# Final-norm row output: all row turns moved after the last FFN, three PSUM bank pairs, reordered row statistics

A Trainium2 kernel in raw Bass, reviewed for correctness before it was run.

## The reference

~~~python
import math
import jax, jax.numpy as jnp
from jax import lax
import numpy as np
D_MODEL = 1024
BATCH = 1
SEQ = 512
DEPTH = 2
DEC_BATCH = 8
DEC_SEQ = 16
PAST_LEN = 128
CHUNK = 64
N_EVEN = (DEPTH + 1) // 2
N_ODD = DEPTH // 2
N_HEADS = 8
N_KV_HEADS = 2
Q_PER_KV = N_HEADS // N_KV_HEADS
HEAD_DIM = 64
ATTN_WIDTH = N_HEADS * HEAD_DIM
KV_WIDTH = N_KV_HEADS * HEAD_DIM
WINDOW = 128
WINDOW_CHUNKS = WINDOW // CHUNK
N_BUCKETS = 32
MAX_DISTANCE = 128
CONV_WIDTH = D_MODEL // 2
CONV_K = 3
IN_WIDTH = ATTN_WIDTH + 2 * KV_WIDTH + 3 * CONV_WIDTH
MIX_WIDTH = ATTN_WIDTH + CONV_WIDTH
SPLIT_POINTS = (ATTN_WIDTH, ATTN_WIDTH + KV_WIDTH, ATTN_WIDTH + 2 * KV_WIDTH,
                ATTN_WIDTH + 2 * KV_WIDTH + CONV_WIDTH, ATTN_WIDTH + 2 * KV_WIDTH + 2 * CONV_WIDTH)
POOL_SIZES = (2, 4, 8, 16)
POOL_GROUPS = len(POOL_SIZES)
POOL_GROUP = D_MODEL // POOL_GROUPS
POOL_MAX = max(POOL_SIZES)
D_FF = 2816
EPS = 1e-6
NEG = -1e30
kernel_name = "hybrid_streaming_encoder_step"
def rms_norm(x, g):
    xf = x.astype(jnp.float32)
    y = xf * lax.rsqrt(jnp.mean(xf * xf, axis=-1, keepdims=True) + EPS)
    return (y * g.astype(jnp.float32)).astype(x.dtype)
def swiglu(h, w_gate, w_up, w_down):
    return (jax.nn.silu(h @ w_gate) * (h @ w_up)) @ w_down
def rel_bucket(rel):
    half = N_BUCKETS // 2
    ret = jnp.where(rel > 0, half, 0)
    n = jnp.abs(rel)
    max_exact = half // 2
    nf = jnp.maximum(n, 1).astype(jnp.float32)
    large = max_exact + (jnp.log(nf / max_exact) / math.log(MAX_DISTANCE / max_exact)
                         * (half - max_exact)).astype(jnp.int32)
    large = jnp.minimum(large, half - 1)
    return ret + jnp.where(n < max_exact, n, large)
def rel_bias(q_pos, k_pos, table):
    b = rel_bucket(k_pos[None, :] - q_pos[:, None])
    bias = jnp.take(table, b, axis=0).astype(jnp.float32)
    return jnp.transpose(bias, (2, 0, 1)).reshape(N_KV_HEADS, Q_PER_KV, q_pos.shape[0], k_pos.shape[0])
def attend(q, k, v, bias, key_valid, sinks):
    s = jnp.einsum('bnqhgd,bnkhd->bnhgqk', q, k).astype(jnp.float32) * (HEAD_DIM ** -0.5) + bias
    if key_valid is not None:
        s = jnp.where(key_valid[None, :, None, None, None, :], s, NEG)
    sink = sinks.astype(jnp.float32).reshape(N_KV_HEADS, Q_PER_KV)[:, :, None, None]
    m = jnp.maximum(jnp.max(s, axis=-1, keepdims=True), sink)
    p = jnp.exp(s - m)
    w = p / (jnp.sum(p, axis=-1, keepdims=True) + jnp.exp(sink - m))
    return jnp.einsum('bnhgqk,bnkhd->bnqhgd', w.astype(v.dtype), v)
def attn_prompt(q, k, v, sinks, table):
    B, S = q.shape[:2]
    nc = S // CHUNK
    kb_len = WINDOW + CHUNK
    qb = q.reshape(B, nc, CHUNK, N_KV_HEADS, Q_PER_KV, HEAD_DIM)
    def band(t):
        tp = jnp.pad(t, ((0, 0), (WINDOW, 0), (0, 0), (0, 0)))
        tp = tp.reshape(B, nc + WINDOW_CHUNKS, CHUNK, N_KV_HEADS, HEAD_DIM)
        return jnp.concatenate([tp[:, j:j + nc] for j in range(WINDOW_CHUNKS + 1)], axis=2)
    offs = jnp.arange(kb_len) - WINDOW
    bias = rel_bias(jnp.arange(CHUNK), offs, table)
    k_pos = jnp.arange(nc)[:, None] * CHUNK + offs[None, :]
    out = attend(qb, band(k), band(v), bias, k_pos >= 0, sinks)
    return out.reshape(B, S, ATTN_WIDTH)
def attn_sample(q, k, v, ck, cv, t0, sinks, table):
    B, T = q.shape[:2]
    kk = jnp.concatenate([ck, k], axis=1)
    vv = jnp.concatenate([cv, v], axis=1)
    q_pos = t0 + jnp.arange(T)
    k_pos = t0 - ck.shape[1] + jnp.arange(kk.shape[1])
    bias = rel_bias(q_pos, k_pos, table)
    out = attend(q[:, None], kk[:, None], vv[:, None], bias, None, sinks)
    return out.reshape(B, T, ATTN_WIDTH)
def short_conv(u, hist, w):
    T = u.shape[1]
    up = jnp.concatenate([hist, u], axis=1)
    y = sum(w[j] * up[:, j:j + T] for j in range(CONV_K))
    return y, up[:, -(CONV_K - 1):]
def pool_mix(h, hist, t0, w_pool, scale):
    B, T, _ = h.shape
    lh = hist.shape[1]
    hp = jnp.concatenate([hist, h], axis=1)
    cs = jnp.pad(jnp.cumsum(hp.astype(jnp.float32), axis=1), ((0, 0), (1, 0), (0, 0)))
    t = jnp.arange(T)
    end = lh + 1 + t
    hf = h.astype(jnp.float32)
    diffs = []
    for g, w in enumerate(POOL_SIZES):
        sl = slice(g * POOL_GROUP, (g + 1) * POOL_GROUP)
        cnt = jnp.minimum(t0 + t + 1, w)
        csg = cs[..., sl]
        mean = (jnp.take(csg, end, axis=1) - jnp.take(csg, end - cnt, axis=1)) / cnt[:, None].astype(jnp.float32)
        diffs.append(mean - hf[..., sl])
    d = jnp.stack(diffs, axis=2).astype(h.dtype)
    y = jnp.einsum('btgc,gce->btge', d, w_pool).reshape(B, T, D_MODEL) * scale
    return y, hp[:, -(POOL_MAX - 1):]
def trunk(x, cache_k, cache_v, cache_conv, cache_pool, t0, norm_g, ffn_w_gate, ffn_w_up, ffn_w_down,
          mix_w_in, mix_w_out, conv_w, attn_sinks, rel_bias_table, pool_w, pool_scale, final_norm_g):
    first = cache_k is None
    B, T = x.shape[:2]
    new_k, new_v, new_conv, new_pool = [], [], [], []
    for layer in range(DEPTH):
        x = x + 0.5 * swiglu(rms_norm(x, norm_g[layer, 0]), ffn_w_gate[layer, 0], ffn_w_up[layer, 0], ffn_w_down[layer, 0])
        h = rms_norm(x, norm_g[layer, 1])
        if layer % 2 == 0:
            e = layer // 2
            q, k, v, bg, cg, xi = jnp.split(h @ mix_w_in[e], SPLIT_POINTS, axis=-1)
            q = q.reshape(B, T, N_KV_HEADS, Q_PER_KV, HEAD_DIM)
            k = k.reshape(B, T, N_KV_HEADS, HEAD_DIM)
            v = v.reshape(B, T, N_KV_HEADS, HEAD_DIM)
            if first:
                a = attn_prompt(q, k, v, attn_sinks[e], rel_bias_table)
                keep = min(WINDOW, T)
                new_k.append(k[:, -keep:])
                new_v.append(v[:, -keep:])
                hist = jnp.zeros((B, CONV_K - 1, CONV_WIDTH), h.dtype)
            else:
                a = attn_sample(q, k, v, cache_k[e], cache_v[e], t0, attn_sinks[e], rel_bias_table)
                new_k.append(k)
                new_v.append(v)
                hist = cache_conv[e]
            c, conv_state = short_conv(cg * xi, hist, conv_w[e])
            new_conv.append(conv_state)
            x = x + jnp.concatenate([a, bg * c], axis=-1) @ mix_w_out[e]
        else:
            o = layer // 2
            hist = jnp.zeros((B, 0, D_MODEL), h.dtype) if first else cache_pool[o]
            p, pool_state = pool_mix(h, hist, t0, pool_w[o], pool_scale[o])
            new_pool.append(pool_state)
            x = x + p
        x = x + 0.5 * swiglu(rms_norm(x, norm_g[layer, 2]), ffn_w_gate[layer, 1], ffn_w_up[layer, 1], ffn_w_down[layer, 1])
    return (rms_norm(x, final_norm_g), jnp.stack(new_k), jnp.stack(new_v), jnp.stack(new_conv), jnp.stack(new_pool))
def setup_inputs(seed: int = 0) -> dict:
    key = jax.random.key(seed)
    ks = jax.random.split(key, 20)
    f32 = jnp.float32
    def nrm(k, shape, s):
        return s * jax.random.normal(k, shape, f32)
    lc = min(WINDOW, PAST_LEN)
    return {
        "x_prompt": nrm(ks[0], (BATCH, SEQ, D_MODEL), 1.0),
        "x_sample": nrm(ks[1], (DEC_BATCH, DEC_SEQ, D_MODEL), 1.0),
        "cache_attn_k": nrm(ks[2], (N_EVEN, DEC_BATCH, lc, N_KV_HEADS, HEAD_DIM), 1.0),
        "cache_attn_v": nrm(ks[3], (N_EVEN, DEC_BATCH, lc, N_KV_HEADS, HEAD_DIM), 1.0),
        "cache_conv": nrm(ks[4], (N_EVEN, DEC_BATCH, CONV_K - 1, CONV_WIDTH), 1.0),
        "cache_pool": nrm(ks[5], (N_ODD, DEC_BATCH, POOL_MAX - 1, D_MODEL), 1.0),
        "norm_g": 1.0 + nrm(ks[6], (DEPTH, 3, D_MODEL), 0.05),
        "ffn_w_gate": nrm(ks[7], (DEPTH, 2, D_MODEL, D_FF), D_MODEL ** -0.5),
        "ffn_w_up": nrm(ks[8], (DEPTH, 2, D_MODEL, D_FF), D_MODEL ** -0.5),
        "ffn_w_down": nrm(ks[9], (DEPTH, 2, D_FF, D_MODEL), D_FF ** -0.5),
        "mix_w_in": nrm(ks[10], (N_EVEN, D_MODEL, IN_WIDTH), D_MODEL ** -0.5),
        "mix_w_out": nrm(ks[11], (N_EVEN, MIX_WIDTH, D_MODEL), MIX_WIDTH ** -0.5),
        "conv_w": nrm(ks[12], (N_EVEN, CONV_K, CONV_WIDTH), CONV_K ** -0.5),
        "attn_sinks": nrm(ks[13], (N_EVEN, N_HEADS), 0.5),
        "rel_bias_table": nrm(ks[14], (N_BUCKETS, N_HEADS), 0.5),
        "pool_w": nrm(ks[15], (N_ODD, POOL_GROUPS, POOL_GROUP, POOL_GROUP), POOL_GROUP ** -0.5),
        "pool_scale": 1.0 + nrm(ks[16], (N_ODD, D_MODEL), 0.1),
        "final_norm_g": 1.0 + nrm(ks[17], (D_MODEL,), 0.05),
    }
def reference(x_prompt, x_sample, cache_attn_k, cache_attn_v, cache_conv, cache_pool, norm_g, ffn_w_gate, ffn_w_up,
              ffn_w_down, mix_w_in, mix_w_out, conv_w, attn_sinks, rel_bias_table, pool_w, pool_scale, final_norm_g):
    y_prompt, k_p, v_p, conv_p, pool_p = trunk(
        x_prompt, None, None, None, None, 0, norm_g, ffn_w_gate, ffn_w_up, ffn_w_down,
        mix_w_in, mix_w_out, conv_w, attn_sinks, rel_bias_table, pool_w, pool_scale, final_norm_g)
    y_sample, k_s, v_s, conv_s, pool_s = trunk(
        x_sample, cache_attn_k, cache_attn_v, cache_conv, cache_pool, PAST_LEN, norm_g, ffn_w_gate, ffn_w_up, ffn_w_down,
        mix_w_in, mix_w_out, conv_w, attn_sinks, rel_bias_table, pool_w, pool_scale, final_norm_g)
    return (y_prompt, y_sample, k_p, v_p, conv_p, pool_p, k_s, v_s, conv_s, pool_s)
_drawn_inputs = setup_inputs
def setup_inputs(seed=0):
    import zlib
    import numpy as np
    out = dict(_drawn_inputs(seed))
    spreads = {}
    factors = {'attn_sinks': 35.656, 'rel_bias_table': 2.917}
    for name, (base, spread) in spreads.items():
        noise = np.random.default_rng([zlib.crc32(name.encode()), seed]).standard_normal(out[name].shape)
        drawn = base * np.exp(spread * noise) if base else spread * noise
        out[name] = __import__('jax').numpy.asarray(drawn.astype(out[name].dtype))
    for name, factor in factors.items():
        out[name] = (out[name] * factor).astype(out[name].dtype)
    return out
~~~

## The kernel before

This version passed the check below.

Parts that the change does not touch are left out, as marked.

~~~python
from contextlib import ExitStack
import numpy as np
import concourse.bass as bass
from concourse import mybir
F32 = mybir.dt.float32
F32R = mybir.dt.float32r
ACT = mybir.ActivationFunctionType
ALU = mybir.AluOpType
AX = mybir.AxisListType
P = 128
D_MODEL, D_FF = 1024, 2816
SEQ, STREAMS, T_NEW = 512, 8, 16
TOKENS = SEQ + STREAMS * T_NEW
HALF = TOKENS // 2
KT = D_MODEL // P
FT = D_FF // P
GROUPS = (4, 6, 6, 6)
PLAIN = GROUPS[0]
FAST = FT - PLAIN
SLOTS = 6
NEXT_TILES = {(0, 3): (0, 0), (1, 3): (0, 1), (2, 3): (1, 0), (3, 1): (1, 1)}
FIRST_CHUNKS = [sum(GROUPS[:g]) for g in range(len(GROUPS))]
assert sum(GROUPS) == FT and max(GROUPS) == SLOTS
CHUNK, WINDOW, HD = 64, 128, 64
NCHUNK = SEQ // CHUNK
PAST = 128
EPS = 1e-6
SCALE = HD ** -0.5
POOL_SIZES = (2, 4, 8, 16)
HIST = 15
BAND = 2 * P + 32
NBUCKETS = 32
LINE = 256
CONV_T = 4
IN_CHUNK = {"ffn0": 0, "mix": 22, "ffn1": 31, "ffn2": 53, "pool": 75, "ffn3": 76}
SPLIT_CHUNK = {"ffn0": 0, "mix": 4, "ffn1": 13, "ffn2": 17, "pool": 21, "ffn3": 22}
IN_UNIT = {"ffn0": 0, "mix": 8, "ffn1": 26, "ffn2": 34, "ffn3": 42}
OUT_UNIT = {"ffn0": 0, "mix": 64, "ffn1": 80, "ffn2": 144, "pool": 208, "ffn3": 224}
OUT_CHUNK = {"ffn0": 0, "mix": 32, "ffn1": 40, "ffn2": 72, "ffn3": 104}
OUT_LANDED = {"ffn0": (0, 16), "mix": (256, 48), "ffn1": (448, 16), "ffn2": (704, 16), "ffn3": (960, 16)}
FFN_INDEX = {"ffn0": 0, "ffn1": 1, "ffn2": 2, "ffn3": 3}
NORM = {"ffn0": 0, "mix": 1, "ffn1": 2, "ffn2": 3, "pool": 4, "ffn3": 5, "end": 6}
SPLIT_NORM = {0: 0, 1: 1, 2: 2, 3: 3, 5: 4}
ROWS_NORM = {4: 0, 6: 1}
FFN_PHASE = ("ffn0", "ffn1", "ffn2", "ffn3")
AFTER = {"ffn0": "mix", "mix": "ffn1", "ffn1": "ffn2", "ffn2": "pool", "pool": "ffn3", "ffn3": "end"}
V_REST, V_SCALE, V_CONV, V_ROWS = 48, 56, 64, 76
WARM = (14, 5, 4)
MIX_CHUNKS = [("kv", 0), ("q", 0), ("q", 1), ("conv", 0), ("conv", 1), ("conv", 2), ("conv", 3), ("gate", 0), ("gate", 1)]
PAIRED = [(a, h) for i in range(4) for h in (0, 1) for a in (2 * i, 2 * i + 1)]
HALVES = [(a, h) for h in (0, 1) for a in range(8)]
MIX_UNITS = [(0, 0), (0, 1)] + [(2 * i + 1 + a, h) for i in range(4) for h in (0, 1) for a in (0, 1)]
ATTN_UNITS = NCHUNK + STREAMS // 2
ROW_TURNS = [(0, 0, P), (1, 0, P), (2, 0, P // 2), (2, P // 2, P), (3, 0, P), (4, 0, P)]
ATTN_FROM = 3
# ... lines 56 to 91 left out
def build(nc, ins, outs):
# ... lines 93 to 97 left out
    line_dram = nc.dram_tensor("bias_lines", (8, CHUNK, LINE), F32, kind="Internal").ap()
    with ExitStack() as stack:
        keep = stack.enter_context
        def sbuf(name, shape, dt=F32):
            return keep(nc.sbuf_tensor(name, shape, dt))
# ... lines 103 to 111 left out
        XG_HI, XG_LO, W_HI, W_LO = (base + 20480 + i for i in (0, 20480, 40960, 57344))
# ... lines 113 to 123 left out
        A_HI, A_LO = arena + 24832, arena + 24832 + 20480
        OUT_HI = arena + 68352 + 2560
        OUT_LO = OUT_HI + 8192
# ... lines 127 to 134 left out
        HID_HI, HID_LO = arena + 36864, arena + 52224
# ... lines 136 to 188 left out
        psum = keep(nc.psum_tensor("psum", [P, 8, 512], F32))
        def sem(name):
            return keep(nc.semaphore(name))
# ... lines 192 to 202 left out
        gate_scaled, silu_done, hidden_done, hidden_hi, hidden_lo = (
            sem("gate_scaled"), sem("silu_done"), sem("hidden_done"), sem("hidden_hi"), sem("hidden_lo"))
        out_mm, x_updated = sem("out_mm"), sem("x_updated")
        sq_done, ss_done, xg_hi_done, xg_lo_done = sem("sq_done"), sem("ss_done"), sem("xg_hi_done"), sem("xg_lo_done")
        rms_done = sem("rms_done")
# ... lines 208 to 219 left out
        branch_done, branch_hi, branch_lo = sem("branch_done"), sem("branch_hi"), sem("branch_lo")
        tail_turned, tail_copied = sem("tail_turned"), sem("tail_copied")
        scores_mm, scores_biased, max_done, exp_done = sem("scores_mm"), sem("scores_biased"), sem("max_done"), sem("exp_done")
        max_found, ident_cleared = sem("max_found"), sem("ident_cleared")
        inv_done, probs_done, probs_turned, probs_copied = sem("inv_done"), sem("probs_done"), sem("probs_turned"), sem("probs_copied")
        values_mm, attn_hi, attn_lo = sem("values_mm"), sem("attn_hi"), sem("attn_lo")
        sum_done, fast_hi, fast_split = sem("sum_done"), sem("fast_hi"), sem("fast_split")
        prod_mm, p1_done, evac_done, gate_done = sem("prod_mm"), sem("p1_done"), sem("evac_done"), sem("gate_done")
        block_made, block_hi, block_lo = sem("block_made"), sem("block_hi"), sem("block_lo")
        band_mm, band_hi, band_lo = sem("band_mm"), sem("band_hi"), sem("band_lo")
        xg_done, row_sums_mm, row_rms_done, row_rstd_done = sem("xg_done"), sem("row_sums_mm"), sem("row_rms_done"), sem("row_rstd_done")
        rows_turned, rows_left, rows_right = sem("rows_turned"), sem("rows_left"), sem("rows_right")
        kv_stored, conv_stored, rows_stored = sem("kv_stored"), sem("conv_stored"), sem("rows_stored")
        def cols(half, lo=0, hi=HALF):
            return slice(half * HALF + lo, half * HALF + hi)
        def turn_bank(i):
            return (4, 5, 2, 3)[i % 4] if i < KT else 4 + i % 2
        def in_bank(phase, u):
            return 2 * (u % 3) if phase == "ffn0" else 2 * (u % 2)
        def out_banks(g, i):
            return 2 if (g, i) == (3, 3) else 4
        def rows_pair(r, i):
            return 0 if r == 0 and i >= 3 else i % 2
        def row_stats(part):
            return [(slice(0, P), slice(0, 2)), (slice(0, 64), slice(2, 3))] if part == 0 else [(slice(0, P), slice(2, 5))]
        def sums_bank(r, part):
            return 0 if (r, part) == (0, 1) else 6
        def sq(i):
            return t1[:, i]
        def attn_views(t, a):
            if t < NCHUNK:
                dst = a[:, 0:4, t * CHUNK:(t + 1) * CHUNK].rearrange("p (a g) q -> p a g q", a=2)
                return [(dst, psum[:, 7, 256:512].rearrange("p (a g q) -> p a g q", a=2, g=2))]
            s = 2 * (t - NCHUNK)
            views = []
            for kv in range(2):
                r = slice(64 * kv, 64 * kv + 64)
                dst = a[r, 0:4, SEQ + s * T_NEW:SEQ + (s + 2) * T_NEW].rearrange("p j (s t) -> p s j t", s=2)
                src = psum[r, 7, 256:512].rearrange("p (s n) -> p s n", s=2)[:, :, 64 * kv:64 * kv + 64]
                views.append((dst, src.rearrange("p s (j t) -> p s j t", j=4)))
            return views
        def conv_views(j, half, tap):
            if half == 0:
                return [(conv_y[:, j, 0:HALF], u_p[:, j % 2, tap:tap + HALF])]
            return [(conv_y[:, j, HALF:SEQ], u_p[:, j % 2, HALF + tap:SEQ + tap]),
# ... lines 265 to 283 left out
        PRODUCTS = ["B11", "B21", "T2", "T3", "T1", "T4", "B22"]
        PRODUCT_BANK = [0, 1, 2, 3, 6, 7, 5]
        BLOCKS = ["T3", "T2", "B11", "B21", "T1", "T4", "B22"]
# ... lines 287 to 290 left out
        MADE = {"B11": 1, "B21": 2, "B12": 3, "B22": 4, "T3": 5, "T1": 6, "T2": 7, "T4": 8}
        block = keep(nc.Block())
        @block.sync
        def _(sp):
# ... lines 295 to 356 left out
            def pool_then_ffn3():
                load_pool()
                load_ffn_in("ffn3", 1, 1, 0)
            def load_x(tile, rows, columns, piece):
                rows, columns = slice(*rows), slice(*columns)
# ... lines 362 to 380 left out
            load_ffn("ffn1", 0, 1, lambda: start_ffn_in("ffn2", 1, 0), lambda: start_ffn_out("ffn2", 1, 0))
            load_ffn("ffn2", 1, 0, pool_then_ffn3, lambda: start_ffn_out("ffn3", 1, 1))
            load_ffn_in("ffn3", 1, 1, 1)
            load_ffn("ffn3", 1, 1, lambda: None, lambda: None)
            for tile in range(5):
                turns = 6 + (1, 2, 4, 5, 6)[tile]
# ... lines 387 to 395 left out
        def _(pe):
# ... lines 397 to 402 left out
                pe.matmul(psum[:, 6 + half, 0:HALF], mean_w[:], ss[:, half], start=True, stop=True).then_inc(mean_mm, 1)
            def start_factor(part):
                pe.wait_ge(factors_done, part + 1)
                at = 0
                for tile, lo, hi in (((0, 0, P), (1, 0, P), (2, 0, 64)), ((2, 64, P), (3, 0, P), (4, 0, P)))[part]:
                    last = pe.matmul(psum[:, 6 + part, at:at + hi - lo], mean_w[lo:hi], factors[lo:hi, tile, lo:hi], start=True, stop=True)
                    at += hi - lo
                last.then_inc(mean_mm, 1)
            def row_sums(r, part):
                m = NORM[("pool", "end")[r]]
                wait(pe, ss_done, 16 * (m - 1) + (16 if part else 14))
                tokens = [(0, 0, P), (1, 0, P), (2, 0, P // 2)] if part == 0 else [(2, 0, P), (3, 0, P), (4, 0, P)]
                for tile, lo, hi in tokens:
                    last = pe.matmul(psum[lo:hi, sums_bank(r, part), tile:tile + 1],
                                     ss[:].rearrange("p a t -> p (a t)")[:, tile * P + lo:tile * P + hi],
                                     mean_w[:, 0:1], start=True, stop=True)
                last.then_inc(row_sums_mm, 1)
            def turn_rows(r, i):
                tile, _, hi = ROW_TURNS[i]
                wait(pe, xg_done, 16 * r + (14 if i < 3 else 15))
                if r == 0 and i == 3:
                    pe.wait_ge(row_rms_done, 2)
                before = i if r == 0 and i >= 3 else i - 1
                wait(pe, rows_left, 6 * r + before)
                wait(pe, rows_right, 6 * r + before)
                for d in range(KT):
                    if i == 3 and d == KT - 1:
                        pe.wait_ge(xg_done, 16 * (r + 1))
                    last = pe.transpose(psum[0:hi, 2 * rows_pair(r, i) + d // 4, (d % 4) * P:(d % 4 + 1) * P],
                                        xg[:, d, tile * P:tile * P + hi], ident[:, :])
                last.then_inc(rows_turned, 1)
            def turn_x(i):
                half, d = i // 8, i % 8
                wait(pe, xg_lo_done, i - (3 if i < KT else 1))
                wait(pe, x_ready, i - (3 if i < KT else 1))
                at = 0
                for tile, lo, hi in (((0, 0, 128), (1, 0, 128), (2, 0, 64)), ((2, 64, 128), (3, 0, 128), (4, 0, 128)))[half]:
                    last = pe.transpose(psum[:, turn_bank(i), at:at + hi - lo], x_nat[lo:hi, tile, d * P:d * P + P], ident[lo:hi, lo:hi])
                    at += hi - lo
                last.then_inc(x_turned, 1)
            def first_unit():
                for k in range(KT):
                    if 1 <= k < 5:
                        turn_x(k + 3)
                    pe.wait_ge(xg_lo_done, k + 1)
# ... lines 448 to 492 left out
            def out_unit(c, d, group_k, v, half, weights, moving, before_k=lambda k: None, banks=2):
                wait(pe, out_split, c + 1)
                wait(pe, x_updated, v - banks + 1)
                for k in range(group_k):
                    before_k(k)
# ... lines 498 to 506 left out
            def fast_in(s, fresh, used):
                for p, (b, bank) in enumerate(zip(PRODUCTS, PRODUCT_BANK)):
# ... lines 509 to 516 left out
                    if p >= 4:
                        wait(pe, x_updated, used)
                    part(bank, p, b)
            def ffn(phase, index):
                m = NORM[phase]
                after = AFTER[phase]
                for pair in range(PLAIN // 2):
                    for q, (j, half) in enumerate(((0, 0), (1, 0), (0, 1), (1, 1))):
                        f = 2 * pair + j
                        if pair == 0 and j == 0 and index:
                            xg_ready(m, half)
                            norm_mean(m, half)
                        if pair == 0 and index == 3 and q == 1:
                            pe.wait_ge(x_updated, OUT_UNIT["ffn3"])
                        if (index, pair, q) == (0, 0, 0):
                            first_unit()
                            continue
                        in_unit(SPLIT_CHUNK[phase] + f, (IN_CHUNK[phase] + f) % 2, in_bank(phase, 4 * pair + q), IN_UNIT[phase] + 4 * pair + q, half,
                                between_first(4 * pair + q) if index == 0 else None, 1 if index else 2)
                for g, gk in enumerate(GROUPS):
                    f0 = sum(GROUPS[:g])
                    for f in range(f0, f0 + gk) if g else ():
                        fast_in(fast_chunk(index, f), index if f == PLAIN else None, OUT_UNIT[phase] + 16 * g)
                    hidden = 44 * index + 2 * (f0 + gk)
                    rows = ROWS_NORM.get(NORM[after]) if g == 3 else None
                    for i in range(4):
                        for q, (j, half) in enumerate(out_order(g, i)):
                            turning = rows is not None and (i, q) == (3, 3)
                            if turning:
                                row_sums(rows, 0)
                                turn_rows(rows, 0)
                                turn_rows(rows, 1)
                            def before_k(k):
                                if i == 0 and j == 0 and k == 0:
                                    pe.wait_ge(hidden_lo, hidden - 2 if half == 0 else hidden)
                                if g and i == 0 and (j, half) == (0, 0) and k == gk - 1:
                                    pe.wait_ge(hidden_lo, hidden - 1)
                                if g and i == 0 and (j, half) == (1, 0) and k == 0:
                                    pe.wait_ge(evac_done, 7 * fast_chunk(index, f0 + gk - 1) + 7)
                                if turning and k == gk - 2:
                                    turn_rows(rows, 2)
                            out_unit(OUT_CHUNK[phase] + 8 * g + 2 * i + j, j, gk, OUT_UNIT[phase] + 16 * g + 4 * i + q, half,
                                     (f_out_hi, f_out_lo), (f_hi, f_lo), before_k, out_banks(g, i))
            pe.wait_ge(mean_ready, 1)
            def keep_busy(n):
                for _ in range(n):
                    pe.matmul(psum[:, 1, 0:P], mean_w[:], mean_w[:], start=True, stop=True)
            keep_busy(WARM[0])
            pe.wait_ge(pool_ready, 1)
            pe.wait_ge(norm_landed, 16)
            pe.transpose(psum[:, 7, 0:V_REST], norm_nat[:, :], ident[0:V_REST, 0:V_REST]).then_inc(vec_turned, 1)
            pe.wait_ge(start_landed[0], 16 * 3)
            turn_x(0)
            turn_x(1)
            keep_busy(WARM[1])
            pe.wait_ge(start_landed[1], 16 * 3)
            turn_x(2)
            turn_x(3)
            keep_busy(WARM[2])
            pe.wait_ge(start_landed[2], 16 * 3)
            pe.wait_ge(dve_ready, 1)
            ffn("ffn0", 0)
# ... lines 579 to 686 left out
            for p, (d, half) in enumerate(PAIRED):
                if p in (0, 2):
                    pe.wait_ge(branch_lo, 4 + 4 * half)
                    pe.wait_ge(attn_lo, ATTN_UNITS)
                out_unit(OUT_CHUNK["mix"] + d, d, 8, OUT_UNIT["mix"] + p, half, (out_hi, out_lo), (a_hi, a_lo))
            ffn("ffn1", 1)
            ffn("ffn2", 2)
            def band(i):
# ... lines 695 to 700 left out
                if i == 2:
                    pe.wait_ge(x_updated, OUT_UNIT["pool"])
                if i == KT:
                    pe.wait_ge(rows_left, 6)
# ... lines 705 to 718 left out
            def pool_product(p):
                half, d = p // KT, p % KT
                g, n = d // 2, IN_CHUNK["pool"]
                if p == 0:
                    pe.wait_ge(in_split, 2 * SPLIT_CHUNK["pool"] + 2)
                wait(pe, x_updated, OUT_UNIT["pool"] + p - 1)
                pe.wait_ge(band_lo, KT * half + 2 * g + 2)
                for k in range(2):
                    block_at = (g * 2 + k) * 2 + d % 2
                    last = product(psum[:, 2 + p % 2, 0:HALF], in_hi[:, n % 2, block_at // 8, block_at % 8],
                                   in_lo[:, n % 2, block_at // 8, block_at % 8],
                                   a_hi[:, g * 2 + k, cols(half)], a_lo[:, g * 2 + k, cols(half)], k == 0, k == 1)
                last.then_inc(out_mm, 1)
            for i in range(2 * KT + 3):
                if i == 3:
                    row_sums(0, 1)
                if i in (4, 5, 6):
                    turn_rows(0, i - 1)
                if i < 2 * KT:
                    band(i)
                if i >= 3:
                    pool_product(i - 3)
            ffn("ffn3", 3)
            turn_rows(1, 3)
            row_sums(1, 1)
            turn_rows(1, 4)
            turn_rows(1, 5)
        @block.scalar
        def _(act):
            def rms(m, half):
                act.wait_ge(mean_mm, 2 * SPLIT_NORM[m] + half + 1)
                act.activation(rstd[:, half], psum[:, 6 + half, 0:HALF], ACT.Sqrt, bias=eps[:, 0:1]).then_inc(rms_done, 1)
            def row_rms(r, part):
                act.wait_ge(row_sums_mm, 2 * r + part + 1)
                bank = sums_bank(r, part)
                for rows, c in row_stats(part):
                    last = act.activation(row_rstd[rows, c], psum[rows, bank, c], ACT.Sqrt, bias=eps[rows, 0:1])
                last.then_inc(row_rms_done, 1)
            def rows_out(r, i):
                tile, lo, hi = ROW_TURNS[i]
                act.wait_ge(rows_turned, 6 * r + i + 1)
                act.wait_ge(row_rstd_done, 2 * (r + 1) + (1 if i < 3 else 2))
                act.activation((h_rows, y_nat)[r][lo:hi, tile, 0:512], psum[lo:hi, 2 * rows_pair(r, i)], ACT.Copy,
                               scale=row_rstd[lo:hi, tile:tile + 1]).then_inc(rows_left, 1)
            def square(i, tile, lo, hi, b):
                columns = slice(0, D_MODEL) if b is None else slice(512 * b, 512 * b + 512)
                wait(act, squared, i - 1)
                act.activation(squares[lo:hi, i % 2, columns], x_nat[lo:hi, tile, columns], ACT.Square,
                               accum_out=sq_sums[lo:hi, b or 0, tile:tile + 1]).then_inc(squared, 1)
# ... lines 768 to 792 left out
            def toward_norm(m, p, d, half, v):
                act.wait_ge(x_updated, v + 1)
                wait(act, ss_done, 16 * (m - 1) + p - 1)
                act.activation(sq(p % 2), x[:, d, cols(half)], ACT.Square).then_inc(sq_done, 1)
# ... lines 797 to 859 left out
            def ffn(phase, index):
# ... lines 861 to 884 left out
                for g, gk in enumerate(GROUPS):
                    f0 = sum(GROUPS[:g])
                    for f in range(f0, f0 + gk) if g else ():
                        s, i = fast_chunk(index, f), f - f0
                        u = 44 * index + 2 * f
                        if i > 0:
                            gate_high(s - 1)
                            weights_late(index, f)
                        act.wait_ge(prod_mm, 7 * s + 1)
                        wait(act, evac_done, 7 * s - 5)
                        act.activation(p1[:, :], psum[:, 0, 0:HALF], ACT.Copy).then_inc(p1_done, 1)
                        if i > 0:
                            hidden_split(i - 1, 1, u, 0)
                        act.wait_ge(evac_done, 7 * s + 1)
                        act.activation(t1[:, 0], t1[:, 0], ACT.Silu).then_inc(gate_done, 1)
                        if i + 1 < gk:
                            weights_early(index, f + 1)
                        hidden_split(i, 0, u + 1, 1)
                    if g:
                        gate_high(s)
                        hidden_split(i, 1, 44 * index + 2 * (f0 + gk), 0)
                    rows = ROWS_NORM.get(NORM[after]) if g == 3 else None
                    for i in range(4):
                        v = OUT_UNIT[phase] + 16 * g + 4 * i
                        for q in range(4):
                            if rows is not None and (i, q) == (3, 3):
                                act.wait_ge(*((conv_stored, 16 * 2), (rows_stored, 16 * 9))[rows])
                                row_rms(rows, 0)
                                for turn in range(3):
                                    rows_out(rows, turn)
                            j, half = out_order(g, i)[q]
                            if half:
                                if i == 3 and g == 3:
                                    if after not in ("mix", "end"):
                                        nxt = "ffn3" if after == "pool" else after
                                        out_hi_split(f_out_hi, j, OUT_LANDED[nxt][0] + OUT_LANDED[nxt][1], first_k(nxt), v + q + 1)
                                else:
                                    k = gk if i < 3 else GROUPS[g + 1]
                                    out_hi_split(f_out_hi, j, landed0 + per * (4 * g + i + 2), k, v + q + 1)
                            if g == 3:
                                toward_norm(NORM[after], 4 * i + q, 2 * i + j, half, v + q)
                            if g == 0:
                                blocks_between(index, phase, i, q)
                            elif g < 3 and (i, q) == (1, 3):
                                weights_early(index, f0 + gk)
                            elif g < 3 and (i, q) == (2, 3):
                                weights_late(index, f0 + gk)
                            if g == 3 and after != "end" and (i, q) in NEXT_TILES:
                                slot, t = NEXT_TILES[i, q]
                                if (slot, t) == (0, 0):
                                    act.wait_ge(prod_mm, 7 * fast_chunk(index + 1, PLAIN))
# ... lines 936 to 1037 left out
            for step, (c, half) in enumerate(MIX_UNITS):
# ... lines 1039 to 1078 left out
                if step == len(MIX_UNITS) - 2:
                    act.wait_ge(scores_mm, ATTN_UNITS)
                    act.wait_ge(scores_biased, ATTN_UNITS)
                    for d in range(2):
                        out_hi_split(out_hi, d, OUT_LANDED["mix"][0] + 48, 8, OUT_UNIT["mix"])
            split_weights(len(MIX_UNITS) - 1)
            for i in range(len(MIX_UNITS) - ATTN_FROM - 1, ATTN_UNITS + 2):
# ... lines 1086 to 1089 left out
            for p, (d, half) in enumerate(PAIRED):
                if half:
                    if d < 6:
                        out_hi_split(out_hi, d, OUT_LANDED["mix"][0] + 48 * ((d + 2) // 2 + 1), 8, OUT_UNIT["mix"] + p + 1)
                    else:
                        out_hi_split(f_out_hi, d, OUT_LANDED["ffn1"][0] + 16, GROUPS[0], OUT_UNIT["mix"] + p + 1)
                toward_norm(NORM["ffn1"], p, d, half, OUT_UNIT["mix"] + p)
            ffn("ffn1", 1)
            ffn("ffn2", 2)
            for i in range(2 * KT + 4):
                if i in (4, 5, 6):
                    rows_out(0, i - 1)
                if i < 2 * KT:
                    act.wait_ge(band_mm, i + 1)
                    act.activation(a_hi[:, i % KT, cols(i // KT)], psum[:, 4 + (i + 2) % 4, 0:HALF], ACT.Copy).then_inc(band_hi, 1)
                if i == 3:
                    row_rms(0, 1)
                if i >= 4:
                    toward_norm(NORM["ffn3"], i - 4, (i - 4) % KT, (i - 4) // KT, OUT_UNIT["pool"] + i - 4)
            act.wait_ge(out_mm, OUT_UNIT["pool"] + 16)
            in_hi_split(IN_CHUNK["ffn3"] + 1)
            ffn("ffn3", 3)
            row_rms(1, 1)
            for turn in (3, 4, 5):
                rows_out(1, turn)
        @block.vector
        def _(dve):
            def in_lo_tile(slot, c, t):
                dve.wait_ge(in_hi_done, 2 * c + t + 1)
                dve.tensor_tensor(in_lo[:, slot, t], in_raw[:, slot, t], in_hi[:, slot, t].bitcast(F32), ALU.subtract).then_inc(in_split, 1)
            def in_lo_split(slot, c):
                in_lo_tile(slot, c, 0)
                in_lo_tile(slot, c, 1)
            def out_lo_split(to_hi, to_lo, slot, c, k):
                wait(dve, out_hi_done, c + 1)
                dve.tensor_tensor(to_lo[:, slot, 0:k], out_raw[:, slot, 0:k], to_hi[:, slot, 0:k].bitcast(F32), ALU.subtract).then_inc(out_split, 1)
            def fast_lo_split(value, to, src):
                dve.wait_ge(fast_hi, value)
                dve.tensor_tensor(weight_slots(in_lo, *to), src, weight_slots(in_hi, *to).bitcast(F32), ALU.subtract).then_inc(fast_split, 1)
            def block_split(index, name):
                hi, lo, made = block_parts[name]
                dve.wait_ge(block_hi, 7 * index + BLOCKS.index(name) + 1)
                dve.tensor_tensor(lo[:], made[:], hi[:].bitcast(F32), ALU.subtract).then_inc(block_lo, 1)
            def normalised(index, m, made, name, high, half):
                for k in range(4):
                    last = dve.scalar_tensor_tensor(made[:, k], x[:, 4 * high + k, cols(half)], vec[:, 8 * m + 4 * high + k:8 * m + 4 * high + k + 1],
                                                    rstd[:, half], ALU.mult, ALU.mult)
                last.then_inc(block_made, 1)
            def toward_norm(m, p, d, half, v=None):
                if m in ROWS_NORM:
                    wait(dve, x_updated, v + 1)
                    dve.tensor_scalar(xg[:, d, cols(half)], x[:, d, cols(half)], vec[:, bass.ds(8 * m + d, 1)], None, ALU.mult).then_inc(xg_done, 1)
                wait(dve, sq_done, 16 * (m - 1) + p + 1)
# ... lines 1143 to 1177 left out
            def update_x(v, d, half, bank, scale):
                wait(dve, out_mm, v + 1)
                dve.scalar_tensor_tensor(x[:, d, cols(half)], psum[:, bank, 0:HALF], scale, x[:, d, cols(half)],
                                         ALU.mult, ALU.add).then_inc(x_updated, 1)
            def norm_factor(m, half):
                dve.wait_ge(rms_done, 2 * SPLIT_NORM[m] + half + 1)
# ... lines 1184 to 1186 left out
            def row_factor(r, part):
# ... lines 1188 to 1191 left out
                dve.wait_ge(row_rstd_done, 2 * (r + 1) + part + 1)
            def rows_out(r, i):
                tile, lo, hi = ROW_TURNS[i]
                dve.wait_ge(rows_turned, 6 * r + i + 1)
# ... lines 1196 to 1230 left out
            def ffn(phase, index):
# ... lines 1232 to 1300 left out
                for g, gk in enumerate(GROUPS):
                    f0 = sum(GROUPS[:g])
                    for f in range(f0, f0 + gk) if g else ():
                        s, i = fast_chunk(index, f), f - f0
                        u = 44 * index + 2 * f
                        early = weights_early(f + 1) if i + 1 < gk else []
                        if i > 0:
                            gate_high(s - 1)
                            hidden_split(i - 1, 0, u - 1, 1)
                            hidden_high(s - 1)
                            weights_late(f)
                            hidden_split(i - 1, 1, u, 0)
                        wait(dve, hidden_done, u - 1)
                        gate_low(s)
                        ups_begun(s, early[0:1])
                        ups(s, u, early[1:2])
                        for split in early[2:3]:
                            fast_lo_split(*split)
                    if g:
                        hidden_split(i, 0, u + 1, 1)
                        gate_high(s)
                        hidden_high(s)
                        hidden_split(i, 1, u + 2, 0)
                    rows = ROWS_NORM.get(NORM[after]) if g == 3 else None
                    for i in range(4):
                        v = OUT_UNIT[phase] + 16 * g + 4 * i
                        for q, (b, half) in enumerate(out_order(g, i)):
                            if rows is not None and (i, q) == (3, 3):
                                dve.wait_ge(*((conv_stored, 16 * 2), (rows_stored, 16 * 9))[rows])
                                row_factor(rows, 0)
                                for turn in range(3):
                                    rows_out(rows, turn)
                            update_x(v + q, 2 * i + b, half, 4 + q % out_banks(g, i), 0.5)
                            if half:
                                if i == 3 and g == 3:
                                    if after not in ("mix", "end"):
                                        nxt = "ffn3" if after == "pool" else after
                                        out_lo_split(f_out_hi, f_out_lo, b, OUT_CHUNK[nxt] + b, first_k(nxt))
                                else:
                                    out_lo_split(f_out_hi, f_out_lo, b, OUT_CHUNK[phase] + 8 * g + 2 * i + 2 + b, GROUPS[g + 1] if i == 3 else gk)
                            if g == 3:
                                toward_norm(NORM[after], 4 * i + q, 2 * i + b, half, v + q)
                            if g == 0:
                                blocks_between(i, q)
                            elif g < 3 and (i, q) == (1, 3):
                                for split in weights_early(f0 + gk):
                                    fast_lo_split(*split)
                            elif g < 3 and (i, q) == (2, 3):
                                weights_late(f0 + gk)
                            if g == 3 and after != "end" and (i, q) in NEXT_TILES:
                                slot, t = NEXT_TILES[i, q]
                                in_lo_tile((IN_CHUNK[after] + slot) % 2, SPLIT_CHUNK[after] + slot, t)
            dve.memset(mean_w[:], 1.0 / D_MODEL).then_inc(mean_ready, 1)
# ... lines 1354 to 1529 left out
            for p, (d, half) in enumerate(PAIRED):
                update_x(OUT_UNIT["mix"] + p, d, half, 4 + d % 2, 1.0)
                if half:
                    if d < 6:
                        out_lo_split(out_hi, out_lo, d % 2, OUT_CHUNK["mix"] + d + 2, 8)
                    else:
                        out_lo_split(f_out_hi, f_out_lo, d % 2, OUT_CHUNK["mix"] + d + 2, GROUPS[0])
                toward_norm(NORM["ffn1"], p, d, half)
            ffn("ffn1", 1)
            ffn("ffn2", 2)
            for i in range(2 * KT + 5):
                if i in (4, 5, 6):
                    rows_out(0, i - 1)
                if 4 <= i < 2 * KT + 4:
                    d = (i - 4) % KT
                    update_x(OUT_UNIT["pool"] + i - 4, d, (i - 4) // KT, 2 + i % 2, vec[:, V_SCALE + d:V_SCALE + d + 1])
                if i < 2 * KT:
                    c = cols(i // KT)
                    dve.wait_ge(band_hi, i + 1)
                    dve.tensor_tensor(a_lo[:, i % KT, c], psum[:, 4 + (i + 2) % 4, 0:HALF], a_hi[:, i % KT, c].bitcast(F32),
                                      ALU.subtract).then_inc(band_lo, 1)
                if i == 3:
                    row_factor(0, 1)
                    dve.memset(ss[:], 0.0).then_inc(ss_cleared, 2)
                if i >= 5:
                    toward_norm(NORM["ffn3"], i - 5, (i - 5) % KT, (i - 5) // KT)
            in_lo_split(IN_CHUNK["pool"] % 2, SPLIT_CHUNK["ffn3"] + 1)
            ffn("ffn3", 3)
            row_factor(1, 1)
            for turn in (3, 4, 5):
                rows_out(1, turn)
        @block.gpsimd
        def _(pool):
            def less(index, made, a, b, newest):
                pool.wait_ge(block_made, 8 * index + MADE[newest])
                for k in range(4):
                    last = pool.tensor_tensor(made[:, k], a[:, k], b[:, k], ALU.subtract)
                last.then_inc(block_made, 1)
            def weight_sum(to, a, b, op):
                for part in (slice(0, 2 * P), slice(2 * P, 4 * P)):
                    last = pool.tensor_tensor(to[:, part], a[:, part], b[:, part], op)
                last.then_inc(sum_done, 1)
            def block_and_weight_sums(phase, index):
                less(index, mix_f[1], b22_f, b12_f, "B22")
                less(index, b12_f, b12_f, b11_f, "T3")
                less(index, mix_f[0], b22_f, b12_f, "T1")
                less(index, mix_f[2], b21_f, mix_f[0], "T2")
                for f in range(PLAIN, FT):
                    s, n = fast_chunk(index, f), IN_CHUNK[phase] + f
                    raw = raw_blocks(n % 2, 0, 4)
                    pool.wait_ge(in_landed[n % 2], landed(n))
                    if f == PLAIN:
# ... lines 1582 to 1608 left out
            block_and_weight_sums("ffn0", 0)
            pool.wait_ge(out_mm, OUT_UNIT["mix"])
            pool.memset(v_t[:, 0:CHUNK], 0.0).then_inc(v_cleared, 1)
            pool.memset(v_both[:], 0.0).then_inc(v_cleared, 1)
# ... lines 1613 to 1631 left out
            block_and_weight_sums("ffn2", 2)
            pool.wait_ge(out_mm, OUT_UNIT["ffn2"] + 49)
            pool.wait_ge(conv_stored, 16 * 2)
            pool.dma_start(h_hist[:, :], cache_pool[0].rearrange("s t c -> (s t) c")).then_inc(pool_landed, 16)
# ... lines 1636 to 1639 left out
            for i in range(STREAMS):
                pool.dma_start(new_pool_s[0, i], h_rows[i * T_NEW + 1:(i + 1) * T_NEW, 4]).then_inc(rows_stored, 16)
            block_and_weight_sums("ffn3", 3)
INPUTS = ["x_prompt", "x_sample", "cache_attn_k", "cache_attn_v", "cache_conv", "cache_pool", "norm_g", "ffn_w_gate",
          "ffn_w_up", "ffn_w_down", "mix_w_in", "mix_w_out", "conv_w", "attn_sinks", "rel_bias_table", "pool_w",
          "pool_scale", "final_norm_g"]
OUTPUTS = [(1, SEQ, D_MODEL), (STREAMS, T_NEW, D_MODEL), (1, 1, WINDOW, 2, HD), (1, 1, WINDOW, 2, HD), (1, 1, 2, 512),
           (1, 1, HIST, D_MODEL), (1, STREAMS, T_NEW, 2, HD), (1, STREAMS, T_NEW, 2, HD), (1, STREAMS, 2, 512),
           (1, STREAMS, HIST, D_MODEL)]
def kernel(**inputs):
# ... lines 1650 to 1653 left out
    for name in INPUTS:
        a = np.ascontiguousarray(inputs[name])
        arrays[f"in_{name}"] = a
        ins.append(nc.dram_tensor(f"in_{name}", a.shape, mybir.dt.from_np(a.dtype), kind="ExternalInput").ap())
    for i, shape in enumerate(OUTPUTS):
        outs.append(nc.dram_tensor(f"out_{i}", shape, F32, kind="ExternalOutput").ap())
# ... lines 1660 to 1663 left out
~~~

## The change

The last output unit of `ffn3` no longer has the first three row transposes of the final norm in front of or inside it, so its matmuls and its update of `x` run sooner. The six turns of round 1 follow the FFN and rotate over three PSUM bank pairs, so PE can be two turns ahead of ScalarE and VectorE. The second part of the row sums is issued after turn 1, so its square root and reciprocal overlap the transposes. Round 0, which feeds the pool layer, keeps its old schedule.

~~~diff
--- before.py
+++ after.py
@@ -238,9 +238,9 @@
             return 2 * (u % 3) if phase == "ffn0" else 2 * (u % 2)
         def out_banks(g, i):
             return 2 if (g, i) == (3, 3) else 4
         def rows_pair(r, i):
-            return 0 if r == 0 and i >= 3 else i % 2
+            return (0 if i >= 3 else i % 2) if r == 0 else i % 3
         def row_stats(part):
             return [(slice(0, P), slice(0, 2)), (slice(0, 64), slice(2, 3))] if part == 0 else [(slice(0, P), slice(2, 5))]
         def sums_bank(r, part):
             return 0 if (r, part) == (0, 1) else 6
@@ -421,9 +421,11 @@
                 tile, _, hi = ROW_TURNS[i]
                 wait(pe, xg_done, 16 * r + (14 if i < 3 else 15))
                 if r == 0 and i == 3:
                     pe.wait_ge(row_rms_done, 2)
-                before = i if r == 0 and i >= 3 else i - 1
+                before = (i if i >= 3 else i - 1) if r == 0 else i - 2
+                if (r, i) == (1, 2):
+                    pe.wait_ge(x_updated, OUT_UNIT["ffn3"] + 64)
                 wait(pe, rows_left, 6 * r + before)
                 wait(pe, rows_right, 6 * r + before)
                 for d in range(KT):
                     if i == 3 and d == KT - 1:
@@ -543,8 +545,9 @@
                         for q, (j, half) in enumerate(out_order(g, i)):
                             turning = rows is not None and (i, q) == (3, 3)
                             if turning:
                                 row_sums(rows, 0)
+                            if turning and rows == 0:
                                 turn_rows(rows, 0)
                                 turn_rows(rows, 1)
                             def before_k(k):
                                 if i == 0 and j == 0 and k == 0:
@@ -552,9 +555,9 @@
                                 if g and i == 0 and (j, half) == (0, 0) and k == gk - 1:
                                     pe.wait_ge(hidden_lo, hidden - 1)
                                 if g and i == 0 and (j, half) == (1, 0) and k == 0:
                                     pe.wait_ge(evac_done, 7 * fast_chunk(index, f0 + gk - 1) + 7)
-                                if turning and k == gk - 2:
+                                if turning and rows == 0 and k == gk - 2:
                                     turn_rows(rows, 2)
                             out_unit(OUT_CHUNK[phase] + 8 * g + 2 * i + j, j, gk, OUT_UNIT[phase] + 16 * g + 4 * i + q, half,
                                      (f_out_hi, f_out_lo), (f_hi, f_lo), before_k, out_banks(g, i))
             pe.wait_ge(mean_ready, 1)
@@ -738,12 +741,13 @@
                     band(i)
                 if i >= 3:
                     pool_product(i - 3)
             ffn("ffn3", 3)
-            turn_rows(1, 3)
+            turn_rows(1, 0)
+            turn_rows(1, 1)
             row_sums(1, 1)
-            turn_rows(1, 4)
-            turn_rows(1, 5)
+            for turn in (2, 3, 4, 5):
+                turn_rows(1, turn)
         @block.scalar
         def _(act):
             def rms(m, half):
                 act.wait_ge(mean_mm, 2 * SPLIT_NORM[m] + half + 1)
@@ -909,9 +913,9 @@
                         for q in range(4):
                             if rows is not None and (i, q) == (3, 3):
                                 act.wait_ge(*((conv_stored, 16 * 2), (rows_stored, 16 * 9))[rows])
                                 row_rms(rows, 0)
-                                for turn in range(3):
+                                for turn in range(0 if rows else 3):
                                     rows_out(rows, turn)
                             j, half = out_order(g, i)[q]
                             if half:
                                 if i == 3 and g == 3:
@@ -1108,10 +1112,12 @@
                     toward_norm(NORM["ffn3"], i - 4, (i - 4) % KT, (i - 4) // KT, OUT_UNIT["pool"] + i - 4)
             act.wait_ge(out_mm, OUT_UNIT["pool"] + 16)
             in_hi_split(IN_CHUNK["ffn3"] + 1)
             ffn("ffn3", 3)
+            rows_out(1, 0)
+            rows_out(1, 1)
             row_rms(1, 1)
-            for turn in (3, 4, 5):
+            for turn in (2, 3, 4, 5):
                 rows_out(1, turn)
         @block.vector
         def _(dve):
             def in_lo_tile(slot, c, t):
@@ -1327,9 +1333,9 @@
                         for q, (b, half) in enumerate(out_order(g, i)):
                             if rows is not None and (i, q) == (3, 3):
                                 dve.wait_ge(*((conv_stored, 16 * 2), (rows_stored, 16 * 9))[rows])
                                 row_factor(rows, 0)
-                                for turn in range(3):
+                                for turn in range(0 if rows else 3):
                                     rows_out(rows, turn)
                             update_x(v + q, 2 * i + b, half, 4 + q % out_banks(g, i), 0.5)
                             if half:
                                 if i == 3 and g == 3:
@@ -1554,10 +1560,12 @@
                 if i >= 5:
                     toward_norm(NORM["ffn3"], i - 5, (i - 5) % KT, (i - 5) // KT)
             in_lo_split(IN_CHUNK["pool"] % 2, SPLIT_CHUNK["ffn3"] + 1)
             ffn("ffn3", 3)
+            rows_out(1, 0)
+            rows_out(1, 1)
             row_factor(1, 1)
-            for turn in (3, 4, 5):
+            for turn in (2, 3, 4, 5):
                 rows_out(1, turn)
         @block.gpsimd
         def _(pool):
             def less(index, made, a, b, newest):
~~~

## The check

The check is the build for the chip, then a run in the instruction-level simulator with its race detector on. The run must end, and the outputs must be finite and agree with the reference within bounds. The ways it can end:

A. it passes
B. a data race: two accesses to the same memory (SBUF, PSUM or DRAM) that nothing orders, a PSUM bank conflict among them
C. a semaphore race: a wait that different increments can meet, or an increment or clear that is not ordered with a wait and can change what the wait sees
D. deadlock or hang: instructions wait on each other for ever, whether the build finds the cycle, the simulator stops, or the run times out
E. NaN or inf turns up in an output or on the way
F. wrong values: finite, but they differ from the reference by more than the check allows
G. a read of memory that was never written or still holds another tile's data, or an access out of bounds
H. the build refuses the kernel: no space, an operand or instruction that the hardware rules do not allow, or a check of the builder such as low-precision accumulation
I. the chip stops the program with an error

## The review, before the run

**PSUM banks.** Round 1 uses pairs (0,1), (2,3), (4,5), then the same again.
- Turns 0 and 1 take banks 0 to 3. These last held fast products, and PE has already passed `evac_done` for the last chunk in group 3. Safe.
- Turn 2 takes banks 4 and 5, which the (3,3) output units used. The new `pe.wait_ge(x_updated, OUT_UNIT["ffn3"] + 64)` waits for 288, which is 224 + 64, the last update. Safe.
- Turns 3, 4 and 5 have `before = i - 2`. They wait for `rows_left` and `rows_right` at 7, 8 and 9, that is, for the readers of turns 0, 1 and 2. Each is the previous user of that pair. Safe.
- Bank 6: `row_sums(1, 1)` no longer follows turn 3's wait on `rows_left`. It still waits for `ss_done` 96, and the last `sq_done` behind that comes after `row_rms(1, 0)` in ScalarE order. Safe.

**Counts and deadlock.** Each of the three engines still does six turns. Waits of 4 and 5 for turns 0 and 1 are met by round 0. ScalarE and VectorE do `rows_out` 0 and 1 before they need the second sums. PE issues turns 0 and 1 and the sums without needing those results. There is no cycle. The `xg_done` waits of 30, 31 and 32 still cover the columns read. The output stores still wait for turn counts that are reached in order.

**Row factors, the least trusted place.** `row_stats(0)` covers columns 0 and 1, and rows 0 to 63 of column 2. `row_stats(1)` is `(slice(0, P), slice(2, 5))`, so it covers rows 0 to 63 of column 2 a second time. The parts overlap in exactly the factors that turn 2 uses: `ROW_TURNS[2]` is `(2, 0, P // 2)`.

Before the change, both engines finished `rows_out(1, 2)` inside `ffn3`, ahead of part 1's statistics. Now ScalarE runs `rows_out(1, 0)`, `rows_out(1, 1)`, `row_rms(1, 1)`, `rows_out(1, 2)`.
1. `row_rms(1, 1)` overwrites `row_rstd[0:128, 2:5]` with a square root, not yet inverted.
2. VectorE's `row_factor(1, 1)` must then turn those entries into reciprocals and raise `row_rstd_done` to 6. Its body is left out, but ScalarE scales by `row_rstd` itself, so the reciprocal has to be written there.
3. ScalarE's `rows_out(1, 2)` waits for `row_rstd_done` at `2 * (r + 1) + (1 if i < 3 else 2)`. For r = 1, i = 2 that is 5, which part 0 already supplied. It then reads `row_rstd[0:64, 2:3]` as its scale.

The other wait, `rows_turned` at 9, does not help. Before turn 2, PE has seen `row_rms_done` from neither engine's part 1, nor `row_rstd_done`. It has seen `ss_done` 96, `x_updated` 288, `xg_done` 30 and the row counts at 6. All of those precede VectorE's `row_factor(1, 1)`. So VectorE's write and ScalarE's read of the same 64 entries are unordered.

ScalarE's own square-root write followed by the scale read also lacks a semaphore. The Trainium skill's VectorE page reports stale reads for a similar unsynchronised ScalarE case, an accumulator output used as the next op's scale.

VectorE itself is safe: `row_factor(1, 1)` waits for 6 before its `rows_out(1, 2)`. Turns 3 to 5 wait for 6 on ScalarE. Turns 0 and 1 read columns 0 and 1, which part 1 leaves alone.

In a real run, eight transposes stand between the sums and the read, so the reciprocal may well land in time and the values may be right. A detector that works from ordering still reports it. If the read came early, rows 256 to 319, columns 0 to 511, would be multiplied by the RMS instead of its inverse. Requiring 6 for turn 2 of round 1 on ScalarE would close it.

**Other points.** Shapes, dtypes and partition starts are those of the earlier turns. No tile is read unwritten.

Chances: A 8%, B 84%, C 2%, D 1%, E 0.5%, F 3%, G 0.5%, H 0.5%, I 0.5%.

Forecast: B

## The result

The version failed with a data race.

~~~text
RaceCondition: Single-core race (core 0)
READ(row_rstd) without proper synchronization with prior op WRITE(row_rstd) which is DVE instruction #2287, but this READ is only synchronized with DVE instructions through #2284.
Prior Instruction I-24543 : DVE Reciprocal wait:S[row_rms_done]>=4 out=[dt.float32@row_rstd_set+2:[[8, 128], [1, 3]]] in=[dt.float32@row_rstd_set+2:[[8, 128], [1, 3]]]  update:S[row_rstd_done]++1
Current Instruction I-19265 : ACT Activation wait:S[row_rstd_done]>=5 out=[dt.float32@y_nat_106_set+2048:[[5120, 64], [1, 512]]] in=[dt.float32@psum_set+2048:[[4096, 64], [1, 512]], 0, dt.float32@row_rstd_set+2:[[8, 64], [1, 1]], 0] func=ActivationFunctionType.Copy  update:S[rows_left]++1
~~~

## The repair

A later version passed the same check. Against the failing version:

~~~diff
--- before.py
+++ after.py
@@ -755,19 +755,19 @@
             def row_rms(r, part):
                 act.wait_ge(row_sums_mm, 2 * r + part + 1)
                 bank = sums_bank(r, part)
                 for rows, c in row_stats(part):
                     last = act.activation(row_rstd[rows, c], psum[rows, bank, c], ACT.Sqrt, bias=eps[rows, 0:1])
                 last.then_inc(row_rms_done, 1)
             def rows_out(r, i):
                 tile, lo, hi = ROW_TURNS[i]
                 act.wait_ge(rows_turned, 6 * r + i + 1)
-                act.wait_ge(row_rstd_done, 2 * (r + 1) + (1 if i < 3 else 2))
+                act.wait_ge(row_rstd_done, 2 * (r + 1) + (1 if i < (3, 2)[r] else 2))
                 act.activation((h_rows, y_nat)[r][lo:hi, tile, 0:512], psum[lo:hi, 2 * rows_pair(r, i)], ACT.Copy,
                                scale=row_rstd[lo:hi, tile:tile + 1]).then_inc(rows_left, 1)
             def square(i, tile, lo, hi, b):
                 columns = slice(0, D_MODEL) if b is None else slice(512 * b, 512 * b + 512)
                 wait(act, squared, i - 1)
                 act.activation(squares[lo:hi, i % 2, columns], x_nat[lo:hi, tile, columns], ACT.Square,
                                accum_out=sq_sums[lo:hi, b or 0, tile:tile + 1]).then_inc(squared, 1)
             def start_rms(part):
                 if part == 0:
~~~

## Why

**The fault.** ScalarE's `rows_out` asks for too few increments of `row_rstd_done` at turn 2 of round 1. The line is `act.wait_ge(row_rstd_done, 2 * (r + 1) + (1 if i < 3 else 2))`. For r = 1, i = 2 it gives 2 × 2 + 1 = 5, the value reached after part 0 of round 1. The 6th increment comes from part 1.

Turn 2 is `(2, 0, P // 2)`, so its scale is rows 0 to 63 of column 2 of `row_rstd`. The second entry of `row_stats(0)` is exactly that block. `row_stats(1)` is `[(slice(0, P), slice(2, 5))]`, and it writes the same block again.

**Why the old order was safe.** ScalarE ran `rows_out(1, 2)` inside `ffn3`, and `row_rms(1, 1)` only afterwards. VectorE's part 1 reciprocal waits for `row_rms_done` at 2 × 1 + 1 + 1 = 4, which `row_rms(1, 1)` raises. So the rewrite had to follow ScalarE's read. A threshold of 5 was correct only because of that order.

**The new order.** ScalarE now runs:
1. `rows_out(1, 0)` and `rows_out(1, 1)`.
2. `row_rms(1, 1)`, which writes square roots over columns 2 to 4 and raises `row_rms_done`.
3. `rows_out(1, 2)`, which reads column 2 as soon as `rows_turned` is 9 and `row_rstd_done` is 5.

Between steps 2 and 3 VectorE must wait for 4, take the reciprocal in place and raise `row_rstd_done` to 6. Nothing makes step 3 wait for that. PE's transposes for turn 2 do not wait for it either, so `rows_turned` carries no such order.

**The message matches.**
- The read has 64 partitions at `row_rstd_set+2`, which is tile 2 with `hi` = 64.
- Its output starts at `y_nat_106_set+2048` in rows of 5120 elements, which is tile 2 of five tiles of 1024.
- Its input starts at `psum_set+2048`, which is 4 × 512. That is bank 4, as `2 * rows_pair(1, 2)` gives.
- Its wait is `S[row_rstd_done]>=5`.
- The earlier write is a `Reciprocal` on 128 partitions and three columns from column 2, waiting for `S[row_rms_done]>=4`. That is part 1 of round 1.

**The repair.** It is one line: `(1 if i < (3, 2)[r] else 2)`. For r = 0 the values do not change. For r = 1, turns 0 and 1 still ask for 5, and turns 2 to 5 ask for 6.

This is a cure. The 6th increment is attached to the reciprocal itself, as the message prints (`update:S[row_rstd_done]++1`). That reciprocal waited for the square root, so ScalarE's read now follows both writes. It adds no cycle, because ScalarE issues `row_rms(1, 1)` before this wait and VectorE issues `row_factor(1, 1)` before its own `rows_out(1, 2)`. The later version passed the same check.

The bank rotation, `before`, the `x_updated` wait and PE's new order are unchanged in the repair, which passed, so none of them had to change. ScalarE's new order is unchanged as well: it is what made the threshold of 5 too low, and the repair raises the threshold.

**Not settled.** The run stopped at the race, so whether its values were wrong is not shown. Which instruction is VectorE #2284 cannot be counted from the lines shown. Nor is it shown whether the detector would also object to ScalarE's own square-root write followed by the read.

## On a chip

It could do harm on a chip: the Trainium skill's "The Big Picture" page says the engines are independent processors and unsynchronised access to the same memory is a real hazard. If ScalarE reads before the reciprocal lands, the code shows that prompt rows 256 to 319, columns 0 to 511, may be scaled by the RMS instead of its inverse, with nothing in the code to report it. How often the timing would go wrong is not shown.

## The review in hindsight

The review named the fault, the engines, the 64 entries and the letter. The deciding step was to compare `row_stats(1)` with `ROW_TURNS[2]` and notice that the parts "overlap in exactly the factors that turn 2 uses". It then evaluated the wait as 5 against an increment that would make 6. It also ruled out the other path by listing what PE had seen before turn 2. Its suggested change, "Requiring 6 for turn 2 of round 1 on ScalarE", is what the repair does.

One remark is weaker than it sounds: "eight transposes stand between the sums and the read, so the reciprocal may well land in time". On ScalarE the square root and the scale read are consecutive, and two `rows_out` come before them. With three bank pairs PE can finish turn 2 while ScalarE is still in those two. In that case the transposes give the reciprocal no time at all. The phrase that PE saw `row_rms_done` "from neither engine's part 1" is also loose, since in the lines printed ScalarE alone raises that semaphore. Neither point touched the forecast.

## What to carry to other kernels

When a change moves a consumer past a later producer of the same buffer, work out each wait threshold again. A value that was enough in the old order may have relied on program order to keep the later write away. Compare the ranges written by successive parts, because a small overlap such as half a column is where an old threshold can go stale. Check every engine that reads the buffer, because one may be covered by an earlier wait while another is not.
